# A change to a kernel

A Trainium2 kernel in raw Bass. Each change is traced through the code before it is run; then its result is given, and at the end why.

## The inputs

From the reference program:

~~~python
D_MODEL = 1024
BATCH = 1
SEQ = 256
DEPTH = 2
GRID_W = 64
NA_HEADS = 16
NA_HEAD_DIM = D_MODEL // NA_HEADS
WIN_H = 8
WIN_W = 16
GQA_Q_HEADS = 16
GQA_KV_HEADS = 4
GQA_HEAD_DIM = D_MODEL // GQA_Q_HEADS
ROPE_THETA = 10000.0
Q_BLOCK = 128
D_FF = D_MODEL * 7 // 2
N_EXPERTS = 8
TOP_K = 2
EPS = 1e-6
N_EVEN = (DEPTH + 1) // 2
N_ODD = DEPTH // 2
kernel_name = "hybrid_natten_axial_gqa_moe_encoder"
_drawn_inputs = setup_inputs
def setup_inputs(seed: int = 0) -> dict:
    key = jax.random.key(seed)
    ks = jax.random.split(key, 16)
    f32 = jnp.float32
    D = D_MODEL
    nq = GQA_Q_HEADS * GQA_HEAD_DIM
    nkv = GQA_KV_HEADS * GQA_HEAD_DIM
    def w(k, shape, fan_in):
        return jax.random.normal(k, shape, f32) * (fan_in ** -0.5)
    return {
        "x": jax.random.normal(ks[0], (BATCH, SEQ, D), f32),
        "norm_g": 1.0 + 0.05 * jax.random.normal(ks[1], (DEPTH, 4, D), f32),
        "na_w_qkv": w(ks[2], (N_EVEN, D, 3 * NA_HEADS * NA_HEAD_DIM), D),
        "na_rpb": 0.02 * jax.random.normal(ks[3], (N_EVEN, NA_HEADS, 2 * WIN_H - 1, 2 * WIN_W - 1), f32),
        "na_w_o": w(ks[4], (N_EVEN, NA_HEADS * NA_HEAD_DIM, D), NA_HEADS * NA_HEAD_DIM),
        "gqa_w_qkv": w(ks[5], (N_ODD, D, nq + 2 * nkv), D),
        "gqa_q_norm": 1.0 + 0.05 * jax.random.normal(ks[6], (N_ODD, GQA_HEAD_DIM), f32),
        "gqa_k_norm": 1.0 + 0.05 * jax.random.normal(ks[7], (N_ODD, GQA_HEAD_DIM), f32),
        "gqa_w_o": w(ks[8], (N_ODD, nq, D), nq),
        "ffn_w_gate": w(ks[9], (N_EVEN, D, D_FF), D),
        "ffn_w_up": w(ks[10], (N_EVEN, D, D_FF), D),
        "ffn_w_down": w(ks[11], (N_EVEN, D_FF, D), D_FF),
        "moe_w_router": w(ks[12], (N_ODD, D, N_EXPERTS), D),
        "moe_w_gate": w(ks[13], (N_ODD, N_EXPERTS, D, D_FF), D),
        "moe_w_up": w(ks[14], (N_ODD, N_EXPERTS, D, D_FF), D),
        "moe_w_down": w(ks[15], (N_ODD, N_EXPERTS, D_FF, D), D_FF),
    }
def setup_inputs(seed=0):
    import zlib
    import numpy as np
    out = dict(_drawn_inputs(seed))
    spreads = {}
    factors = {}
    for name, (base, spread) in spreads.items():
        noise = np.random.default_rng([zlib.crc32(name.encode()), seed]).standard_normal(out[name].shape)
        drawn = base * np.exp(spread * noise) if base else spread * noise
        out[name] = __import__('jax').numpy.asarray(drawn.astype(out[name].dtype))
    for name, factor in factors.items():
        out[name] = (out[name] * factor).astype(out[name].dtype)
    return out
~~~

## The kernel

This version passes the check below. Parts that the changes do not touch are left out, as marked.

~~~python
from contextlib import ExitStack
import numpy as np
import concourse.bass as bass
from concourse import mybir
F32 = mybir.dt.float32
F32R = mybir.dt.float32r
I32 = mybir.dt.int32
ACT = mybir.ActivationFunctionType
ALU = mybir.AluOpType
AX = mybir.AxisListType
P = 128
D = 1024
SEQ = 256
T = SEQ // P
KC = D // P
# ... lines 16 to 22 left out
D_FF = D * 7 // 2
E = 8
# ... lines 25 to 29 left out
NORM_HEADS = HEADS + KV_HEADS
MASKED = -1e30
COLS = 512
# ... lines 33 to 39 stand in the diff
O0 = Q0 + 2 * (3 * D // COLS)
F0 = O0 + 2 * (D // COLS)
Q1 = F0 + FFN_PIECES
O1 = Q1 + 2 * (QKV1 // COLS)
J0 = O1 + 2 * (D // COLS)
JOB_COLS = E + 1
C_IDENT, C_BEFORE, C_ONES, C_IOTA = 0, P, 2 * P, 3 * P
C_TRI = C_IOTA + SEQ
C_COS = C_TRI + E * E
C_SIN = C_COS + T * HD
C_ALL = C_SIN + T * HD
def constants():
# ... lines 52 to 56 left out
    c[:, C_TRI:C_TRI + E * E] = np.tril(np.ones((E, E)), -1).reshape(1, -1)
# ... lines 58 to 71 left out
def encoder_kernel(nc, x, norm_g, na_w_qkv, na_rpb, na_w_o, gqa_w_qkv, gqa_q_norm, gqa_k_norm, gqa_w_o,
# ... lines 73 to 75 left out
    with ctx:
        def sb(name, shape, dt=F32, scope=None):
            return (scope or ctx).enter_context(nc.sbuf_tensor(name, shape, dt))
# ... lines 79 to 84 left out
        nrm = sb("nrm", [P, T, D])
        act_hi = sb("act_hi", [P, KC, SEQ], F32R)
        act_lo = sb("act_lo", [P, KC, SEQ], F32R)
        gain = sb("gain", [P, 2, D])
        cst = sb("cst", [P, C_ALL])
        wr = sb("wr", [P, KC, E])
# ... lines 91 to 94 left out
        part, meansq, std, rstd = (small[:, 4 * i:4 * i + 2] for i in range(4))
# ... lines 96 to 120 left out
        layer1.close()
        attn.close()
        ffn = ExitStack()
        hid = sb("hid", [P, T, COLS], F32, ffn)
        sil = sb("sil", [P, T, COLS], F32, ffn)
        hT_hi = sb("hT_hi", [P, 2, T, PK * P], F32R, ffn)
        hT_lo = sb("hT_lo", [P, 2, T, PK * P], F32R, ffn)
        tok_hi = sb("tok_hi", [P, T, D], F32R, ffn)
        tok_lo = sb("tok_lo", [P, T, D], F32R, ffn)
        y_sb = sb("y_sb", [P, D], F32, ffn)
        routing = ExitStack()
        fT = sb("fT", [P, KC, SEQ], F32, routing)
        routing.close()
        second = ExitStack()
# ... lines 135 to 140 stand in the diff
        pick_gT = sb("pick_gT", [P, T, P], F32, ffn)
        logit = sb("logit", [P, T, E], F32, ffn)
        pair = sb("pair", [P, T, E, E], F32, ffn)
        pair2 = sb("pair2", [P, T, E, E], F32, ffn)
        chosen = sb("chosen", [P, T, E], F32, ffn)
        gate = sb("gate", [P, T, E], F32, ffn)
        pos = sb("pos", [P, T, E], F32, ffn)
        r8 = sb("r8", [P, 6, E], F32, ffn)
        r1 = sb("r1", [P, 16], F32, ffn)
        prod8 = sb("prod8", [P, T, E], F32, ffn)
# ... lines 151 to 153 left out
        wide = sb("wide", [P, E], I32, ffn)
        ffn.close()
        ps = ctx.enter_context(nc.psum_tensor("ps", [P, 8, COLS], F32))
        landed = [sem(f"piece_landed_{i}") for i in range(RAW)]
        hi_ready, lo_ready, piece_used = sem("hi_ready"), sem("lo_ready"), sem("piece_used")
        x_in, cst_in, gain_in = [sem("x_in_0"), sem("x_in_1")], sem("cst_in"), [sem("gain_in_0"), sem("gain_in_1")]
        bias_in, bias_masked, qk_gain_in, wr_in = sem("bias_in"), sem("bias_masked"), sem("qk_gain_in"), sem("wr_in")
        ident_in, gain_used = sem("ident_in"), sem("gain_used")
        sumsq_ready, meansq_ready, std_ready = sem("sumsq_ready"), sem("meansq_ready"), sem("std_ready")
        nrm_ready, nrm_turned, act_hi_ready, act_ready = (
            sem("nrm_ready"), sem("nrm_turned"), sem("act_hi_ready"), sem("act_ready"))
        h_ready, tile0_done, scaled_ready = sem("h_ready"), sem("tile0_done"), sem("scaled_ready")
# ... lines 166 to 175 left out
        tok_hi_ready, tok_ready, fT_ready, logits_ready = (
            sem("tok_hi_ready"), sem("tok_ready"), sem("fT_ready"), sem("logits_ready"))
        logits_kept, logits_exp, chosen_ready, pos_ready, wide_ready = (
            sem("logits_kept"), sem("logits_exp"), sem("chosen_ready"), sem("pos_ready"), sem("wide_ready"))
        cur_ready, pick_ready, gathered, x_hi_ready, x_ready = (
            sem("cur_ready"), sem("pick_ready"), sem("gathered"), sem("x_hi_ready"), sem("x_ready"))
        pick_turned, pickT_ready, y_kept, scattered, y_added = (
            sem("pick_turned"), sem("pickT_ready"), sem("y_kept"), sem("scattered"), sem("y_added"))
        pick2_ready, gathered2, x2_hi_ready, x2_ready, pick2_turned, pick2T_ready = (
            sem("pick2_ready"), sem("gathered2"), sem("x2_hi_ready"), sem("x2_ready"), sem("pick2_turned"),
# ... lines 186 to 225 left out
        PRODUCTS = {1: (O0, 0, F0), 3: (Q1 - 2, 4, Q1), 5: (O1, 0, J0)}
# ... lines 227 to 245 left out
        def _(sp):
            def load(n, src, job=0):
                if not isinstance(n, int) or n >= RAW or not isinstance(job, int):
                    sp.wait_ge(lo_ready, job * FFN_PIECES + n - RAW + 1)
# ... lines 250 to 260 left out
            for t in range(T):
                sp.wait_ge(h_ready, 4 * T - T + t + 1)
# ... lines 263 to 265 left out
        def _(pool):
            def load_gain(k):
# ... lines 268 to 270 left out
                pool.dma_start(gain[:, k % 2, :], g.to_broadcast([P, D])).then_inc(gain_in[k % 2], 16)
# ... lines 272 to 281 left out
            for a in range(2):
# ... lines 283 to 288 left out
                pool.wait_ge(bias_masked, 2 * a + 1)
                pool.affine_select(out=b[:, :, WIN_W:], in_=b[:, :, WIN_W:], compare_op=ALU.is_ge, fill=MASKED,
                                   base=WIN_W // 2 - 1 - WIN_W + GRID_W - 1, pattern=[[0, rows], [-1, edge]],
                                   channel_multiplier=-1).then_inc(bias_masked, 1)
            pool.dma_start(cst[:, P:], consts[:, P:]).then_inc(cst_in, 16)
            for k in range(2, 5):
                load_gain(k)
            for i, g in enumerate((gqa_q_norm, gqa_k_norm)):
                pool.dma_start(qk_gain[:, i, :], g.to_broadcast([P, HD])).then_inc(qk_gain_in, 16)
            for k in range(5, 8):
                load_gain(k)
            pool.dma_start(wr[:], moe_w_router[0].rearrange("(b p) e -> p b e", p=P)).then_inc(wr_in, 16)
        @block.scalar
        def _(act):
            split_at = [0]
            def split_until(end, job=None):
                for n in range(split_at[0], end):
                    base = 0 if job is None else job
                    act.wait_ge(landed[n % RAW], (base * (FFN_PIECES // RAW) + n // RAW + 1) * 16)
                    if n >= SPLIT:
                        act.wait_ge(piece_used, base * FFN_PIECES + n - SPLIT + 1)
                    act.activation(w_hi[:, n % SPLIT], raw[:, n % RAW], ACT.Copy).then_inc(hi_ready, 1)
                split_at[0] = end
# ... lines 312 to 317 left out
            def square_h(k, t):
# ... lines 319 to 321 left out
                else:
                    act.wait_ge(h_ready, T * (k // 2) - T + t + 1)
                act.activation(junk[:], h[:, t, :], ACT.Square, accum_out=sumsq[:, t, 0:1]).then_inc(sumsq_ready, 1)
            def square_product(k, t, j):
# ... lines 326 to 328 left out
                act.activation(junk[:, 0:COLS], ps[:, PRODUCTS[k][1] + 2 * t + j, :], ACT.Square,
                               accum_out=sumsq[:, t, j:j + 1]).then_inc(sumsq_ready, 1)
            def keep_turned(k, t):
                act.wait_ge(nrm_turned, T * (k // 2) + t + 1)
                bank = TURN_BANK[k] + 2 * t
                act.activation(act_hi[:, :, t * P:(t + 1) * P],
                               ps[:, bank:bank + 2, :].rearrange("p b (c n) -> p (b c) n", c=4), ACT.Copy
                               ).then_inc(act_hi_ready, 1)
            def norms(k):
                after = PRODUCTS[k][2]
                act.preload_act_table(ACT.Sqrt)
                if k == 3:
                    split_until(after + 1)
                square_product(k, 0, 0)
                if k != 3:
                    square_product(k, 1, 0)
                    split_until(after + 1)
                square_product(k, 0, 1)
                root(k, 0)
                square_h(k + 1, 0)
                root(k + 1, 0)
# ... lines 350 to 369 stand in the diff
                        act.activation(dst, src, ACT.Copy).then_inc(s["o_hi_ready"], 1)
                    if u < units:
# ... lines 372 to 380 left out
                    if 1 <= u <= units:
                        act.wait_ge(s["probs_turned"], u)
                        if u >= 3:
                            act.wait_ge(s["o_ready"], u - 2)
# ... lines 385 to 390 stand in the diff
                    last = first_piece(s) + 3
                    split_until(base + last + 3, job)
                    act.wait_ge(piece_used, pieces + (base + last + 1))
                    act.activation(sil[:], ps[:, 0:4:2, :], ACT.Silu).then_inc(s_of["silu"], 1)
                    if s > 0:
                        split_until(base + min(last + 4, FFN_PIECES), job)
                    act.wait_ge(s_of["turned"], steps + s + 1)
                    act.activation(hT_hi[:, s % 2], ps[:, 0:4:2, :], ACT.Copy).then_inc(s_of["hT_hi"], 1)
                split_until(base + FFN_PIECES, job)
# ... lines 400 to 403 left out
            for t in range(T):
                keep_turned(0, t)
                split_until(t + 1)
            for j in range(6):
                split_until(min(Q0 + 2 * j + 2 + 2, O0))
                act.wait_ge(piece_used, Q0 + 2 * j + 2)
                b = 4 * (j % 2)
                if j < 4:
# ... lines 412 to 416 left out
                    else:
                        act.activation(kT[:, chunks, :], ps[:, b:b + 4, 0:SEQ], ACT.Copy).then_inc(qkv_kept[0], 1)
# ... lines 419 to 429 left out
            def keep_heads(j):
# ... lines 431 to 433 left out
                act.activation(dst.rearrange("p c (t n) -> p c t n", t=T), src, ACT.Copy).then_inc(heads_kept, 1)
            for j in range(3):
                heads = KV_HEADS if j == 0 else 8
                split_until(min(Q1 + 2 * j + 4, O1))
                act.wait_ge(piece_used, Q1 + 2 * j + 2)
# ... lines 439 to 443 left out
                act.activation(qkv[:, :, c0:c0 + COLS], ps[:, 2 * j:2 * j + 2, :], ACT.Copy).then_inc(qkv_kept[1], 1)
# ... lines 445 to 449 left out
            keep_heads(2)
            attention(1, O1)
# ... lines 452 to 464 stand in the diff
            act.preload_act_table(ACT.Silu)
            def keep_gathered(j, bank=6):
                act.wait_ge(gathered, j + 1)
                act.activation(slots(act_hi, 0), gathered_in(bank), ACT.Copy).then_inc(x_hi_ready, 1)
            def start_job(j):
                split_at[0] = J0 + SPLIT if isinstance(j, int) else J0
# ... lines 471 to 477 stand in the diff
                start_job(j)
                act.sem_inc(pick2T_ready, 1)
                act.sem_inc(x2_hi_ready, 1)
                for s in range(STEPS):
                    split_until(J0 + 6 * s + (4 if s else 6), j)
                    act.wait_ge(piece_used, j * FFN_PIECES + (J0 + first_piece(s) + 4))
                    act.activation(sil[:, 0, :], ps[:, 2 * (s % 2), :], ACT.Silu).then_inc(fj["silu"], 1)
                    split_until(J0 + min(6 * s + 8, FFN_PIECES), j)
# ... lines 486 to 493 stand in the diff
                act.activation(pick_gT2[:], ps[:, 1, 0:T * P].rearrange("p (t n) -> p t n", t=T), ACT.Copy
                               ).then_inc(pick2T_ready, 1)
                act.wait_ge(gathered2, j + 1)
                act.activation(slots(act_hi, 1), gathered_in(6), ACT.Copy).then_inc(x2_hi_ready, 1)
                swiglu_both_tiles(J0, fj, j)
# ... lines 499 to 505 stand in the diff
            with act.Fori(1, E) as j:
                by_width(act, j, wide_job, narrow_job)
            act.preload_act_table(ACT.Sqrt)
            for t in range(T):
                free_junk(7, t, 0)
                act.wait_ge(y_added, E * T + t + 1)
                act.activation(junk[:], nrm[:, t, :], ACT.Square, accum_out=sumsq[:, t, 0:1]).then_inc(sumsq_ready, 1)
                root(7, t)
        @block.vector
        def _(dve):
            split_at = [0]
            links = [0]
            def link(ins):
                links[0] += 1
                ins.then_inc(dve_chain, 1)
                dve.wait_ge(dve_chain, links[0])
            def split_until(end, job=None):
                for n in range(split_at[0], end):
                    base = 0 if job is None else job
                    dve.wait_ge(hi_ready, base * FFN_PIECES + n + 1)
                    dve.tensor_tensor(w_lo[:, n % SPLIT], raw[:, n % RAW], w_hi[:, n % SPLIT].bitcast(F32),
                                      ALU.subtract).then_inc(lo_ready, 1)
                split_at[0] = end
# ... lines 529 to 539 left out
            def normalise(k, t):
                inverse(k, t)
                dve.scalar_tensor_tensor(nrm[:, t, :], h[:, t, :], rstd[:, t:t + 1], gain[:, 0, :],
                                         ALU.mult, ALU.mult).then_inc(nrm_ready, 1)
            def keep_turned(k, t):
# ... lines 545 to 547 left out
                dve.tensor_tensor(act_lo[:, :, tok], ps[:, bank:bank + 2, :].rearrange("p b (c n) -> p (b c) n", c=4),
                                  act_hi[:, :, tok].bitcast(F32), ALU.subtract).then_inc(act_ready, 1)
            def norms(k):
                n, bank, after = PRODUCTS[k]
                def scale(t, j):
                    dve.wait_ge(sumsq_ready, SUMS[k, t, j])
                    cols = slice(j * COLS, (j + 1) * COLS)
                    dve.tensor_tensor(nrm[:, t, cols], ps[:, bank + 2 * t + j, :], gain[:, 1, cols], ALU.mult
                                      ).then_inc(scaled_ready, 1)
                    if j == 0:
                        link(dve.tensor_scalar(part[:, t:t + 1], sumsq[:, t, 0:1], 1.0 / D, EPS, ALU.mult, ALU.add))
                def add(t, beside=lambda: None):
# ... lines 560 to 564 left out
                    dve.wait_ge(scaled_ready, 2 * T * (k // 2) + done)
                    dve.scalar_tensor_tensor(h[:, t, :], nrm[:, t, :], rstd[:, t:t + 1], h[:, t, :],
                                             ALU.mult, ALU.add).then_inc(h_ready, 1)
                    dve.wait_ge(h_ready, T * (k // 2) + t + 1)
                dve.wait_ge(gain_in[1], 16 * (k // 2 + 1))
                dve.wait_ge(gain_in[0], 16 * ((k + 1) // 2 + 1))
                if k == 3:
                    split_until(after + 1)
                scale(0, 0)
                if k != 3:
                    scale(1, 0)
                    split_until(after + 1)
                add(0)
                mean_square(k + 1, 0)
                normalise(k + 1, 0)
# ... lines 580 to 586 stand in the diff
                dve.sem_inc(gain_used, 2)
                split_until(after + SPLIT)
                if k != 5:
                    keep_turned(k + 1, 1)
            def attention(i, following):
# ... lines 592 to 598 stand in the diff
                        banks = ps[:, 2 * (u % 2):2 * (u % 2) + 2, :]
                        if i == 0:
                            if u >= 2:
                                dve.wait_ge(s["probs_turned"], u - 1)
                            for q in range(4):
                                par, b = q // 2, q % 2
                                link_max = dve.tensor_tensor_reduce(
                                    sc[:, u % 2, q, :], banks[:, par, b * SEQ:(b + 1) * SEQ],
                                    bias[:, 4 * a + par + 2 * b, 2 - 2 * t:6 - 2 * t, :].rearrange("p i n -> p (i n)"),
                                    1.0, -3e38, ALU.add, ALU.max, pmax[:, u % 2, q:q + 1])
                            link_max.then_inc(s["biased"], 1)
                            dve.wait_ge(s["biased"], u + 1)
                            dve.tensor_scalar(nmax[:, u % 2, :], pmax[:, u % 2, :], -1.0, None, ALU.mult
# ... lines 612 to 615 left out
                    if 1 <= u <= units:
                        half = (u - 1) % 2
                        dve.wait_ge(s["exp_ready"], u)
                        link(dve.reciprocal(rsums[:, half, :], psums[:, half, :]))
                        for q in range(4):
                            last = dve.tensor_scalar(sc[:, half, q, :], sc[:, half, q, :], rsums[:, half, q:q + 1],
                                                     None, ALU.mult)
                        last.then_inc(s["probs_ready"], 1)
                    if u >= 3:
                        dve.wait_ge(s["o_hi_ready"], u - 2)
# ... lines 626 to 631 stand in the diff
                for g, scale in enumerate((HD ** -0.5, 1.0)):
                    for t in range(T):
                        cos = cst[:, C_COS + t * HD:C_COS + (t + 1) * HD]
# ... lines 635 to 637 left out
                        link(dve.scalar_tensor_tensor(qk_cos[:, g, t, :], cos, scale, qk_gain[:, g, :],
                                                      ALU.mult, ALU.mult))
                        for b in range(2):
                            link(dve.scalar_tensor_tensor(swapped[:, :, b, :], sin[:, :, b, :], scale,
                                                          other[:, :, 1 - b, :], ALU.mult, ALU.mult))
            def rotate_heads(j):
# ... lines 644 to 650 left out
                link(dve.tensor_reduce(head_ss[:, j, :, 0:n], rb, AX.X, ALU.add))
                dve.tensor_scalar(head_ms[:, j, :, 0:n], head_ss[:, j, :, 0:n], 1.0 / HD, EPS, ALU.mult, ALU.add
# ... lines 653 to 674 left out
            def swiglu_both_tiles(base, s_of, job=None):
                steps = 0 if job is None else job * STEPS
                for s in range(STEPS):
# ... lines 678 to 680 left out
                    dve.tensor_tensor(hid[:], sil[:], ps[:, 1:4:2, :], ALU.mult).then_inc(s_of["hid"], 1)
# ... lines 682 to 694 left out
            dve.wait_ge(nrm_ready, T)
            dve.sem_inc(gain_used, 1)
            for t in range(T):
                keep_turned(0, t)
                split_until(t + 1)
            split_until(O0)
            dve.wait_ge(bias_masked, 4)
            attention(0, O0)
            split_until(F0)
# ... lines 704 to 707 left out
            for j in range(3):
                split_until(min(Q1 + 2 * j + 4, O1))
                rotate_heads(j)
# ... lines 711 to 716 stand in the diff
            tri = cst[:, C_TRI:C_TRI + E * E]
            lj = logit[:].unsqueeze(2).to_broadcast([P, T, E, E])
            le = logit[:].unsqueeze(3).to_broadcast([P, T, E, E])
            dve.tensor_tensor(pair[:], lj, le, ALU.is_gt)
            link(dve.tensor_tensor(pair2[:], lj, le, ALU.is_equal))
            link(dve.tensor_tensor(pair2[:].rearrange("p t e j -> p t (e j)"), pair2[:].rearrange("p t e j -> p t (e j)"),
                                   tri.unsqueeze(1).to_broadcast([P, T, E * E]), ALU.mult))
            link(dve.tensor_tensor(pair[:], pair[:], pair2[:], ALU.add))
            link(dve.tensor_reduce(prod8[:], pair[:], AX.X, ALU.add))
# ... lines 726 to 728 left out
            link(dve.tensor_tensor(gate[:], gate[:], chosen[:], ALU.mult))
            link(dve.tensor_reduce(r1[:, 2:2 + T], gate[:], AX.X, ALU.add))
            link(dve.reciprocal(r1[:, 4:4 + T], r1[:, 2:2 + T]))
            for t in range(T):
                link(dve.tensor_scalar(job_gate[:, t, 0:E], gate[:, t, :], r1[:, 4 + t:5 + t], None, ALU.mult))
            dve.wait_ge(pos_ready, 1)
            link(dve.scalar_tensor_tensor(pos[:], ps[:, 1, 0:T * E].rearrange("p (t e) -> p t e", t=T), 1.0,
                                          chosen[:], ALU.add, ALU.mult))
            dve.tensor_scalar(wide[:], ps[:, 1, T * E:(T + 1) * E], float(P), None, ALU.is_gt).then_inc(wide_ready, 1)
            dve.tensor_scalar(job_pos[:, :, 0:E], pos[:], -1.0, None, ALU.add)
            dve.memset(job_pos[:, :, E:JOB_COLS], -1.0)
            link(dve.memset(job_gate[:, :, E:JOB_COLS], 0.0))
            def one_hot(first_slot, ready):
                iota = cst[:, C_IOTA + first_slot:C_IOTA + first_slot + P]
# ... lines 743 to 748 stand in the diff
                if used is not None:
                    dve.wait_ge(used, j)
# ... lines 751 to 754 left out
                one_hot(0, pick_ready)
            def keep_gathered(j, bank=6):
                dve.wait_ge(x_hi_ready, j + 1)
# ... lines 758 to 765 stand in the diff
                first = isinstance(j, int)
                split_at[0] = J0 + SPLIT if first else J0
                split_until(J0 + SPLIT, j)
                if not first:
                    dve.wait_ge(y_added, T * j)
                    add_outputs(j - 1)
            def narrow_job(j):
                start_job(j)
                dve.sem_inc(pick2_ready, 4)
                dve.sem_inc(x2_ready, 1)
                for s in range(STEPS):
                    split_until(J0 + 6 * s + (4 if s else 6), j)
                    dve.wait_ge(fj["silu"], j * STEPS + s + 1)
                    dve.tensor_tensor(hid[:, 0, :], sil[:, 0, :], ps[:, 2 * (s % 2) + 1, :], ALU.mult
                                      ).then_inc(fj["hid"], 1)
                    if s == STEPS - 1:
                        build_pick(j + 1, pick_turned)
                    split_until(J0 + min(6 * s + 8, FFN_PIECES), j)
                    dve.wait_ge(fj["hT_hi"], j * STEPS + s + 1)
                    dve.tensor_tensor(hT_lo[:, 0, 0, :], ps[:, 2 * (s % 2), :], hT_hi[:, 0, 0, :].bitcast(F32),
                                      ALU.subtract).then_inc(fj["hT"], 1)
                keep_gathered(j + 1)
            def wide_job(j):
                start_job(j)
                dve.wait_ge(pick_turned, j + 1)
                one_hot(P, pick2_ready)
                dve.wait_ge(x2_hi_ready, j + 1)
                dve.tensor_tensor(slots(act_lo, 1), gathered_in(6), slots(act_hi.bitcast(F32), 1), ALU.subtract
                                  ).then_inc(x2_ready, 1)
# ... lines 795 to 804 stand in the diff
                dve.memset(nrm[:, t, :], 0.0).then_inc(y_added, 1)
            keep_gathered(0)
            by_width(dve, 0, wide_job, narrow_job)
            with dve.Fori(1, E) as j:
                by_width(dve, j, wide_job, narrow_job)
            dve.wait_ge(y_added, E * T)
# ... lines 811 to 821 stand in the diff
                wh, wl = w_hi[:, slot, b, :], w_lo[:, slot, b, :]
                pe.matmul(out, hi, wh, start=start, stop=False)
                pe.matmul(out, hi, wl, start=False, stop=False)
                return pe.matmul(out, lo, wh, start=False, stop=stop)
            def take(n, job=None):
                pe.wait_ge(lo_ready, (0 if job is None else job * FFN_PIECES) + n + 1)
            def turn_norm(k, t):
                if k == 0 and t == 0:
                    pe.wait_ge(ident_in, 16)
                pe.wait_ge(nrm_ready, T * (k // 2) + t + 1)
                for c in range(KC):
                    ins = pe.transpose(ps[:, TURN_BANK[k] + 2 * t + c // 4, (c % 4) * P:(c % 4 + 1) * P],
                                       nrm[:, t, c * P:(c + 1) * P], ident)
                ins.then_inc(nrm_turned, 1)
            def token_blocks(n, half, t, bank):
                for b in range(PK):
                    c = PK * half + b
                    tok = slice(t * P, (t + 1) * P)
                    last = product(ps[:, bank, :], act_hi[:, c, tok], act_lo[:, c, tok], n % SPLIT, b,
                                   c == 0, c == KC - 1)
                return last
            def two_pieces(n, banks, job=None):
                for half in range(2):
# ... lines 845 to 847 left out
                    last.then_inc(piece_used, 1)
            def two_pieces_turning(n, banks, k):
                turn_norm(k, 0)
                pe.wait_ge(act_ready, T * (k // 2) + 1)
                for t in range(T):
# ... lines 853 to 855 left out
                    for half in range(2):
# ... lines 857 to 859 left out
                        if t == 1:
                            last.then_inc(piece_used, 1)
            def output_product(n):
                two_pieces(n, lambda t: 2 * t)
                for t in range(T):
                    for half in range(2):
# ... lines 866 to 868 left out
                        if t == 1:
                            last.then_inc(piece_used, 1)
# ... lines 871 to 922 left out
            def swiglu_both_tiles(base, s_of, first_gate, first_up, job=None):
                steps = 0 if job is None else job * STEPS
                for s in range(STEPS):
# ... lines 926 to 933 left out
                    if s >= 1:
# ... lines 935 to 937 left out
                        last.then_inc(piece_used, 1)
# ... lines 939 to 943 left out
                    if s >= 1:
# ... lines 945 to 947 left out
                        last.then_inc(piece_used, 1)
# ... lines 949 to 951 left out
            for j in range(4):
                if j >= 2:
                    pe.wait_ge(qkv_kept[0], j - 1)
                for half in range(2):
# ... lines 956 to 966 left out
                    last.then_inc(piece_used, 1)
# ... lines 968 to 976 left out
            for t in range(T):
                for half in range(2):
# ... lines 979 to 982 left out
                    last.then_inc(tile0_done if t == 0 else piece_used, 1)
# ... lines 984 to 1005 left out
            attention(1, lambda head: head // 4,
                      lambda c, head: qkv[:, c, v_at + (head // 4) * HD:v_at + (head // 4 + 1) * HD],
# ... lines 1008 to 1018 stand in the diff
            last.then_inc(logits_ready, 1)
            pe.wait_ge(chosen_ready, 1)
            before, ones = cst[:, C_BEFORE:C_BEFORE + P], cst[:, C_ONES:C_ONES + P]
            pe.matmul(ps[:, 1, 0:E], before, chosen[:, 0, :], start=True, stop=True)
            pe.matmul(ps[:, 1, E:2 * E], ones, chosen[:, 0, :], start=True, stop=False)
            pe.matmul(ps[:, 1, E:2 * E], before, chosen[:, 1, :], start=False, stop=True)
            pe.matmul(ps[:, 1, 2 * E:3 * E], ones, chosen[:, 0, :], start=True, stop=False)
            pe.matmul(ps[:, 1, 2 * E:3 * E], ones, chosen[:, 1, :], start=False, stop=True).then_inc(pos_ready, 1)
            def gather_slots(banks, signal):
                for c in range(KC):
                    o = ps[:, banks[c // 4], (c % 4) * P:(c % 4 + 1) * P]
                    for t in range(T):
                        pe.matmul(o, tok_hi[:, t, c * P:(c + 1) * P], pick[:, t, :], start=(t == 0), stop=False)
                        last = pe.matmul(o, tok_lo[:, t, c * P:(c + 1) * P], pick[:, t, :], start=False,
# ... lines 1033 to 1041 stand in the diff
            def scatter(parts):
                for t, bank in enumerate((4, 2)):
                    for half in range(2):
                        for i, (to_token, y) in enumerate(parts):
# ... lines 1046 to 1052 stand in the diff
                pe.sem_inc(pick2_turned, 1)
                for s in range(STEPS):
                    n = J0 + first_piece(s)
                    q = 2 * (s % 2)
                    if s == 1:
                        pe.wait_ge(y_added, T * j + T)
                    for m in range(4):
# ... lines 1060 to 1062 left out
                        token_blocks(n + m, m % 2, 0, q + m // 2).then_inc(piece_used, 1)
                        if m == 1 and s >= 1:
                            turn_hidden(j, s - 1)
                    if s >= 1:
                        pe.wait_ge(fj["hT"], j * STEPS + s)
                        for half in range(2):
                            take(n + 4 + half, j)
                            down_blocks(n + 4 + half, s - 1, half, 0, 0, 4).then_inc(piece_used, 1)
                turn_hidden(j, STEPS - 1)
                gather(j + 1)
                pe.wait_ge(fj["hT"], j * STEPS + STEPS)
                for half in range(2):
# ... lines 1075 to 1092 stand in the diff
                        token_blocks(n + half, half, 1, 2).then_inc(piece_used, 1)
                pe.wait_ge(x_ready, j + 1)
                swiglu_both_tiles(J0, fj, first_gate, lambda: pe.wait_ge(pick2T_ready, j + 1), j)
                pe.wait_ge(fj["hT"], j * STEPS + STEPS)
                gather(j + 1, (1, 3))
                for half in range(2):
                    n = J0 + FFN_PIECES - 2 + half
                    take(n, j)
                    for t in range(T):
# ... lines 1102 to 1110 stand in the diff
                    last = pe.transpose(ps[:, 2 * (s % 2), b * P:(b + 1) * P], hid[:, 0, b * P:(b + 1) * P], ident)
# ... lines 1112 to 1118 stand in the diff
                by_width(pe, j, wide_job, narrow_job)
_INS = ["x", "norm_g", "na_w_qkv", "na_rpb", "na_w_o", "gqa_w_qkv", "gqa_q_norm", "gqa_k_norm", "gqa_w_o",
        "ffn_w_gate", "ffn_w_up", "ffn_w_down", "moe_w_router", "moe_w_gate", "moe_w_up", "moe_w_down"]
def kernel(**inputs):
# ... lines 1123 to 1132 left out
    args.append(nc.dram_tensor("out_0", (1, SEQ, D), F32, kind="ExternalOutput").ap())
# ... lines 1134 to 1136 left out
~~~

## The check

Each version is built for the chip and then run in the instruction-level simulator with its race detector on. The run must end, and the outputs must be finite and agree with the reference within bounds. A version can fail by a data race, a semaphore race, a deadlock, NaN or inf, wrong values, a read of memory that it has not written, or a refusal by the build. The simulator fills memory that was never written with NaN and refuses most reads of bytes that still belong to an earlier tile.

## Change 1, to the kernel above

~~~diff
--- before.py
+++ after.py
@@ -33,7 +33,6 @@
 PK = 4
 RAW = 6
 SPLIT = 3
-SPLIT_UNIT = 3
 STEPS = D_FF // COLS
 FFN_PIECES = 6 * STEPS
 Q0 = 0
@@ -135,6 +134,9 @@
         y_sb2 = sb("y_sb2", [P, D], F32, second)
         pick_gT2 = sb("pick_gT2", [P, T, P], F32, second)
         second.close()
+        last = ExitStack()
+        scaled_sum = sb("scaled_sum", [P, T, D], F32, last)
+        last.close()
         ffn.enter_context(nc.sbuf_tensor("under_fT", [P, KC, SEQ], F32))
         pick = sb("pick", [P, T, P], F32R, ffn)
         pick_g = sb("pick_g", [P, T, P], F32, ffn)
@@ -350,20 +352,31 @@
                 if k == 3:
                     square_product(k, 1, 0)
                 square_product(k, 1, 1)
-                if k != 5:
+                if k == 5:
+                    keep_fT(0)
+                else:
                     keep_turned(k + 1, 0)
                 root(k, 1)
-                split_until(after + 2)
+                if k != 5:
+                    split_until(after + 2)
                 square_h(k + 1, 1)
                 root(k + 1, 1)
+                if k == 5:
+                    keep_fT(1)
                 split_until(after + SPLIT)
                 if k != 5:
                     keep_turned(k + 1, 1)
+            def keep_fT(t):
+                act.wait_ge(nrm_turned, T * 3 + t + 1)
+                act.activation(fT[:, :, t * P:(t + 1) * P],
+                               ps[:, 4 + 2 * t:6 + 2 * t, :].rearrange("p b (c n) -> p (b c) n", c=4), ACT.Copy
+                               ).then_inc(fT_ready, 1)
+                act.wait_ge(nrm_ready, T * 3 + t + 1)
+                act.activation(tok_hi[:, t, :], nrm[:, t, :], ACT.Copy).then_inc(tok_hi_ready, 1)
             def attention(i, following):
                 s = att[i]
                 units = 2 * HEADS // 4
                 for u in range(units + 3):
-                    split_until(max(following, min(following + u - SPLIT_UNIT, following + SPLIT)))
                     if u >= 3:
                         act.wait_ge(s["o_ready"], u - 2)
                         dst, src = outputs(i, u - 3, act_hi)
@@ -385,6 +398,8 @@
                         act.activation(pT[:, (u - 1) % 2].rearrange("p a n -> p (a n)"),
                                        ps[:, 4:6, :].rearrange("p b n -> p (b n)"), ACT.Copy
                                        ).then_inc(s["pT_ready"], 1)
+                    if u < SPLIT:
+                        split_until(following + u + 1)
             def swiglu_both_tiles(base, s_of, job=None):
                 pieces, steps = (0, 0) if job is None else (job * FFN_PIECES, job * STEPS)
                 for s in range(STEPS):
@@ -452,13 +467,6 @@
             split_until(J0)
             norms(5)
             act.preload_act_table(ACT.Exp)
-            for t in range(T):
-                act.wait_ge(nrm_turned, T * 3 + t + 1)
-                act.activation(fT[:, :, t * P:(t + 1) * P],
-                               ps[:, 4 + 2 * t:6 + 2 * t, :].rearrange("p b (c n) -> p (b c) n", c=4), ACT.Copy
-                               ).then_inc(fT_ready, 1)
-            for t in range(T):
-                act.activation(tok_hi[:, t, :], nrm[:, t, :], ACT.Copy).then_inc(tok_hi_ready, 1)
             act.wait_ge(logits_kept, 1)
             for t in range(T):
                 act.activation(gate[:, t, :], logit[:, t, :], ACT.Exp, bias=r1[:, t:t + 1]).then_inc(logits_exp, 1)
@@ -471,7 +479,7 @@
                 split_until(J0 + SPLIT, j)
                 act.wait_ge(pick_turned, j + 1)
                 if not isinstance(j, int):
-                    act.wait_ge(scattered, j)
+                    act.wait_ge(scattered, T * j)
                 act.activation(pick_gT[:], ps[:, 1, 0:T * P].rearrange("p (t n) -> p t n", t=T), ACT.Copy
                                ).then_inc(pickT_ready, 1)
             def narrow_job(j):
@@ -486,8 +494,10 @@
                     act.wait_ge(fj["turned"], j * STEPS + s + 1)
                     act.activation(hT_hi[:, 0, 0, :], ps[:, 2 * (s % 2), :], ACT.Copy).then_inc(fj["hT_hi"], 1)
                 keep_gathered(j + 1)
-                act.wait_ge(piece_used, j * FFN_PIECES + (J0 + FFN_PIECES))
-                act.activation(y_sb[:], ps[:, 4:6, :].rearrange("p b n -> p (b n)"), ACT.Copy).then_inc(y_kept, 1)
+                for half in range(2):
+                    act.wait_ge(piece_used, j * FFN_PIECES + (J0 + FFN_PIECES - 1 + half))
+                    act.activation(y_sb[:, half * COLS:(half + 1) * COLS], ps[:, 4 + half, :], ACT.Copy
+                                   ).then_inc(y_kept, 1)
             def wide_job(j):
                 start_job(j)
                 act.wait_ge(pick2_turned, j + 1)
@@ -499,7 +509,7 @@
                 keep_gathered(j + 1, 1)
                 act.wait_ge(piece_used, j * FFN_PIECES + (J0 + FFN_PIECES))
                 act.activation(y_sb[:], ps[:, 4:6, :].rearrange("p b n -> p (b n)"), ACT.Copy)
-                act.activation(y_sb2[:], ps[:, 6:8, :].rearrange("p b n -> p (b n)"), ACT.Copy).then_inc(y_kept, 1)
+                act.activation(y_sb2[:], ps[:, 6:8, :].rearrange("p b n -> p (b n)"), ACT.Copy).then_inc(y_kept, 2)
             keep_gathered(0)
             act.wait_ge(wide_ready, 1)
             by_width(act, 0, wide_job, narrow_job)
@@ -580,7 +590,8 @@
                 if k == 3:
                     scale(1, 0)
                 add(1, lambda: k != 5 and keep_turned(k + 1, 0))
-                split_until(after + 2)
+                if k != 5:
+                    split_until(after + 2)
                 mean_square(k + 1, 1)
                 normalise(k + 1, 1)
                 dve.wait_ge(nrm_ready, T * ((k + 1) // 2 + 1))
@@ -592,7 +603,6 @@
                 s = att[i]
                 units = 2 * HEADS // 4
                 for u in range(units + 3):
-                    split_until(max(following, min(following + u - SPLIT_UNIT, following + SPLIT)))
                     if u < units:
                         a, t = u // 2, u % 2
                         dve.wait_ge(s["scores_ready"], u + 1)
@@ -626,6 +636,8 @@
                         lo, src = outputs(i, u - 3, act_lo)
                         hi, _ = outputs(i, u - 3, act_hi.bitcast(F32))
                         dve.tensor_tensor(lo, src, hi, ALU.subtract).then_inc(s["o_split"], 1)
+                    if 1 <= u <= SPLIT:
+                        split_until(following + u)
             def head_tables():
                 dve.wait_ge(cst_in, 16)
                 dve.wait_ge(qk_gain_in, 32)
@@ -711,6 +723,10 @@
             attention(1, O1)
             split_until(J0)
             norms(5)
+            for t in range(T):
+                dve.wait_ge(tok_hi_ready, t + 1)
+                dve.tensor_tensor(tok_lo[:, t, :], nrm[:, t, :], tok_hi[:, t, :].bitcast(F32), ALU.subtract
+                                  ).then_inc(tok_ready, 1)
             dve.wait_ge(logits_ready, 1)
             link(dve.tensor_copy(logit[:], ps[:, 0, 0:T * E].rearrange("p (t e) -> p t e", t=T)))
             dve.tensor_reduce(r1[:, 0:T], logit[:], AX.X, ALU.max, negate=True).then_inc(logits_kept, 1)
@@ -743,6 +759,7 @@
                 for t in range(T):
                     dve.tensor_scalar(pick[:, t, :], iota, cur[:, 0, t:t + 1], None, ALU.is_equal
                                       ).then_inc(ready, 1)
+                for t in range(T):
                     dve.tensor_scalar(pick_g[:, t, :], iota, cur[:, 0, t:t + 1], cur[:, 1, t:t + 1],
                                       ALU.is_equal, ALU.mult).then_inc(ready, 1)
             def build_pick(j, used=None):
@@ -758,8 +775,8 @@
                 dve.tensor_tensor(slots(act_lo, 0), gathered_in(bank), slots(act_hi.bitcast(F32), 0),
                                   ALU.subtract).then_inc(x_ready, 1)
             def add_outputs(j):
-                dve.wait_ge(scattered, j + 1)
                 for t, b in enumerate((4, 2)):
+                    dve.wait_ge(scattered, T * j + (t + 1))
                     dve.tensor_tensor(nrm[:, t, :], nrm[:, t, :],
                                       ps[:, b:b + 2, :].rearrange("p b n -> p (b n)"), ALU.add).then_inc(y_added, 1)
             def start_job(j):
@@ -795,10 +812,6 @@
                 swiglu_both_tiles(J0, fj, j)
                 keep_gathered(j + 1, 1)
             build_pick(0)
-            for t in range(T):
-                dve.wait_ge(tok_hi_ready, t + 1)
-                dve.tensor_tensor(tok_lo[:, t, :], nrm[:, t, :], tok_hi[:, t, :].bitcast(F32), ALU.subtract
-                                  ).then_inc(tok_ready, 1)
             dve.wait_ge(nrm_turned, 4 * T)
             dve.wait_ge(tok_ready, T)
             for t in range(T):
@@ -811,11 +824,14 @@
             add_outputs(E - 1)
             dve.wait_ge(gain_in[1], 16 * 4)
             for t in range(T):
+                dve.wait_ge(y_added, (E + 1) * T - T + t + 1)
+                dve.tensor_tensor(scaled_sum[:, t, :], nrm[:, t, :], gain[:, 1, :], ALU.mult).then_inc(scaled_ready, 1)
+            for t in range(T):
                 mean_square(7, t)
                 inverse(7, t)
-                link(dve.scalar_tensor_tensor(nrm[:, t, :], nrm[:, t, :], rstd[:, t:t + 1], gain[:, 1, :],
-                                              ALU.mult, ALU.mult))
-                dve.tensor_tensor(h[:, t, :], h[:, t, :], nrm[:, t, :], ALU.add).then_inc(h_ready, 1)
+                dve.wait_ge(scaled_ready, 2 * T * 3 + t + 1)
+                dve.scalar_tensor_tensor(h[:, t, :], scaled_sum[:, t, :], rstd[:, t:t + 1], h[:, t, :],
+                                         ALU.mult, ALU.add).then_inc(h_ready, 1)
         @block.tensor
         def _(pe):
             def product(out, hi, lo, slot, b, start, stop):
@@ -1008,11 +1024,10 @@
                       last_heads)
             pe.wait_ge(att[1]["o_split"], 8)
             output_product(O1)
+            pe.wait_ge(wr_in, 16)
             for t in range(T):
                 turn_norm(6, t)
-            pe.wait_ge(wr_in, 16)
-            pe.wait_ge(fT_ready, T)
-            for t in range(T):
+                pe.wait_ge(fT_ready, t + 1)
                 for c in range(KC):
                     last = pe.matmul(ps[:, 0, t * E:(t + 1) * E], fT[:, c, t * P:(t + 1) * P], wr[:, c, :],
                                      start=(c == 0), stop=(c == KC - 1))
@@ -1033,9 +1048,10 @@
                                          stop=(t == T - 1))
                 last.then_inc(signal, 1)
             def gather(j, banks=(6, 7)):
-                pe.wait_ge(pick_ready, 4 * j + 4)
+                pe.wait_ge(pick_ready, 4 * j + T)
                 gather_slots(banks, gathered)
-            def turn_pick(signal):
+            def turn_pick(signal, ready, j):
+                pe.wait_ge(ready, 4 * j + 4)
                 for t in range(T):
                     last = pe.transpose(ps[:, 1, t * P:(t + 1) * P], pick_g[:, t, :], ident)
                 last.then_inc(signal, 1)
@@ -1046,7 +1062,7 @@
                             last = pe.matmul(ps[:, bank + half, :], to_token[:, t, :],
                                              y[:, half * COLS:(half + 1) * COLS],
                                              start=(i == 0), stop=(i == len(parts) - 1))
-                last.then_inc(scattered, 1)
+                    last.then_inc(scattered, 1)
             def narrow_job(j):
                 pe.wait_ge(x_ready, j + 1)
                 pe.sem_inc(gathered2, 1)
@@ -1075,18 +1091,18 @@
                     n = J0 + FFN_PIECES - 2 + half
                     take(n, j)
                     down_blocks(n, STEPS - 1, half, 0, 0, 4).then_inc(piece_used, 1)
-                pe.wait_ge(y_kept, j + 1)
+                pe.wait_ge(y_kept, 2 * j + 2)
                 scatter([(pick_gT, y_sb)])
-                turn_pick(pick_turned)
+                turn_pick(pick_turned, pick_ready, j + 1)
             def wide_job(j):
                 def first_gate(n):
                     for half in range(2):
                         take(n + half, j)
                         token_blocks(n + half, half, 0, 0)
-                    pe.wait_ge(pick2_ready, 4 * j + 4)
+                    pe.wait_ge(pick2_ready, 4 * j + T)
                     gather_slots((6, 7), gathered2)
                     pe.wait_ge(pickT_ready, j + 1)
-                    turn_pick(pick2_turned)
+                    turn_pick(pick2_turned, pick2_ready, j)
                     pe.wait_ge(y_added, T * j + T)
                     pe.wait_ge(x2_ready, j + 1)
                     for half in range(2):
@@ -1102,9 +1118,9 @@
                         last = down_blocks(n, STEPS - 1, half, (STEPS - 1) % 2, t, 4 + 2 * t)
                     last.then_inc(piece_used, 1)
                 pe.wait_ge(x_ready, j + 2)
-                pe.wait_ge(y_kept, j + 1)
+                pe.wait_ge(y_kept, 2 * j + 2)
                 scatter([(pick_gT, y_sb), (pick_gT2, y_sb2)])
-                turn_pick(pick_turned)
+                turn_pick(pick_turned, pick_ready, j + 1)
             def turn_hidden(j, s):
                 pe.wait_ge(fj["hid"], j * STEPS + s + 1)
                 for b in range(PK):
@@ -1112,7 +1128,7 @@
                 last.then_inc(fj["turned"], 1)
             pe.wait_ge(tok_ready, T)
             gather(0)
-            turn_pick(pick_turned)
+            turn_pick(pick_turned, pick_ready, 0)
             pe.wait_ge(wide_ready, 1)
             by_width(pe, 0, wide_job, narrow_job)
             with pe.Fori(1, E) as j:
~~~

### Trace

1. The hunks in order.
 - `SPLIT_UNIT` is removed.
 - A new scope `last` holds `scaled_sum` [P, T, D] F32, opened and closed after `second`, before `under_fT`.
 - ACT `norms`: for k == 5, `keep_fT(t)` replaces the later fT/tok_hi loops, and `split_until(after + 2)` is skipped.
 - ACT and DVE `attention`: the split moves to the end of the unit.
 - ACT `start_job`: the wait on `scattered` becomes `T * j`.
 - Narrow `y_sb` copy in halves, `y_kept` +2 per job; wide `y_kept` +2.
 - DVE: tok_lo moves ahead of the logits; `one_hot` is reordered; `add_outputs` waits per tile; the tail uses `scaled_sum` and `scaled_ready`.
 - PE: router per tile; `gather` waits for `4j+T`; `turn_pick` gets its own wait; `scatter` increments per tile; `y_kept` waits for `2j+2`.

2. Split pieces in attention. ACT at u = 0, 1, 2 calls `split_until(following + u + 1)`; DVE at u = 1, 2, 3 calls `split_until(following + u)`. Both reach following+3 = following+SPLIT, as the old range did at u = 6 (`min(following + 3, ...)`). ACT for n >= SPLIT waits `piece_used` >= n-2: pieces following-3..following-1 must be used. For i = 0, following = O0 and PE's QKV products, which consume O0-1, precede attention on PE. For u = 0, n = O0 needs piece_used >= O0-2.
 Could PE need an ACT result of attention before releasing those pieces? ACT reaches u = 0's end after issuing exp for u = 0. The QKV1 loop has `act.wait_ge(piece_used, Q1 + 2 * j + 2)` with j up to 2, so Q1+6 = O1 is reached before attention 1: closed. For attention 0, the loop j in 0..5 waits up to Q0+12 = O0: closed too.

3. DVE in attention: at u = 1 DVE waits `hi_ready` for following+1, which ACT gives at the end of its u = 0. ACT at u = 0 needs DVE's biased/nmax of u = 0, issued earlier. ACT's u = 1 needs probs_turned 1, which needs DVE's probs_ready 1, given earlier in DVE's u = 1. No cycle. The raw slot release through `lo_ready` in `load` keeps its order.

4. `norms(5)`, after = J0. Does PE's `turn_norm(6, 0)` get its data? DVE: add(0), normalise(6,0), nrm_ready 3*2+1 = 7. PE turns tile 0 into `ps[:, TURN_BANK[6] + ...]`; ACT reads banks 4+2t as before, so TURN_BANK[6] = 4 on the unchanged reader. ACT order: square_product(5,1,1), keep_fT(0) waiting nrm_turned 7 and nrm_ready 7, root(5,1), square_h(6,1), root(6,1), keep_fT(1).
 DVE's `add(1, beside)` needs root(5,1), which ACT gives after keep_fT(0). keep_fT(0) needs only DVE's normalise(6,0), which is before add(1). No cycle.

5. Banks during that window: product 5 lies in banks 0..3 (PRODUCTS[5] bank 0). Now PE, after turn_norm(6,0) and `fT_ready >= 1`, runs the tile 0 router matmuls into `ps[:, 0, 0:8]`. Bank 0 holds product tile 0 half 0, read by DVE `scale(0,0)` and by ACT `square_product(5,0,0)`. Are those complete? The ACT one precedes keep_fT(0) on ACT's queue; DVE's scale(0,0) waited for its sumsq_ready, and DVE's add(0) waited scaled_ready, then h_ready, then normalise, nrm_ready 7. PE waits nrm_ready 7. Those reads are done. Bank 1 to 3 are untouched. With t = 1, `start=(c == 0)` at columns 8:16 clears the bits in bank 0, not the data of the finished tile 0 group; that matches the Trainium skill's statement on PSUM.

6. Is fT's memory free at tile 0 time? fT shares addresses with the `second` scope and now `last`, and `under_fT` reserves the same 8192 bytes. fT [P,8,256] F32 is 8 KiB per partition; `scaled_sum` [P,2,1024] F32 is 8192 bytes, the same. But ffn overlays attn/layer1 memory: fT lies over attention buffers, and tok_hi as well. Attention 1's last readers: act_hi gets o, `o_split` 8 precedes output_product on PE, and ACT's writes come after square_product, dependent on that product. The PE readers of qkv/pT ended before output_product in PE order, and the product's completion is observed through piece_used. DVE's last attention reads precede o_split. Closed. tok_hi gets the same ordering.

7. tok_lo on DVE: after norms(5), waits `tok_hi_ready` t+1, with nrm written earlier by DVE and waited on through `dve.wait_ge(nrm_ready, T * ((k + 1) // 2 + 1))` = 8. The memset of nrm later waits `tok_ready >= T` and nrm_turned 8; ACT's tok_hi read is covered through tok_hi_ready. ACT's Exp preload follows; `act.wait_ge(logits_kept, 1)` stands. DVE then waits logits_ready, which PE gives from fT_ready 2. ACT's keep_fT(1) is before its `split_until(after + SPLIT)`. J0's splits on ACT need piece_used through J0, given by output_product(O1). Fine. DVE's `split_until(after + SPLIT)` waits for hi_ready, which ACT supplies after keep_fT(1), and keep_fT(1) needs nrm_ready 8, issued before. Fine.

8. `pick_ready`: one_hot increments T for pick then T for pick_g. The wait at `4j+2` can be met only by the pick increments of job j, in-order DVE completions. Those increments come from one engine, so +1s land in order; job j+1's pick build needs the earlier gather used. In narrow jobs `dve.sem_inc(pick2_ready, 4)` maintains 4 per job. pick write hazard: the next build rewrites pick after `build_pick(j + 1, pick_turned)`, wait pick_turned >= j+1 (`dve.wait_ge(used, j)` with j+1). pick_turned of job j comes after gather(j) on PE, in order: closed. In wide, pick2_ready `4j+T` for gather, `4j+4` for turn; fine.

9. `y_kept`: narrow PE waits 2j+2 = both halves. ACT half 0 reads bank 4 after piece_used FFN_PIECES-1, while PE writes bank 5 for half 1: different banks. `y_sb` rewrite at job j: ACT's start_job waits scattered >= T*j, all scatters of j-1. Scatter tile 0 (banks 4,5) runs after both halves are kept. DVE add_outputs tile 0 reads banks 4,5 after scattered 2j+1 while PE writes banks 2,3: distinct. PE's next use of bank 2: `if s == 1: pe.wait_ge(y_added, T*j+T)`. Bank 1's turn_pick is read by ACT behind its wait on `pick_turned`, and PE rewrites the bank only behind `pickT_ready`.

10. Tail: y_added initial memsets give 2, then E*2 more: 18 total. ACT waits `E*T+t+1` = 17, 18; DVE waits (9)*2-2+t+1 = 17, 18. scaled_ready: through norms k = 1,3,5, four each = 12; the tail waits 2*2*3+t+1 = 13, 14: right. `scaled_sum` over y_sb2/pick_gT2: PE's last reads of those are in scatter, observed by scattered 16 before add_outputs(E-1) ends. ACT's writes there precede. The nrm is read concurrently by ACT and DVE, no writer. `h` in place is elementwise on equal addresses; store waits h_ready 4T-T+t+1 = 7, 8. The h_ready count 6 before: consistent. rstd from `inverse(7, t)` precedes it with a wait on scaled_ready in between, not on rstd. `inverse`'s body is left out, but `normalise` uses rstd straight after `inverse`, so it ends linked.

11. Gain slot 1 for the tail: gain_in[1] waited at 64, unchanged. The name `last` in the outer scope is an ExitStack; inner functions assign local `last`. In the tensor block, `last` is assigned there too. Harmless.

12. Riskiest access: the tile 0 router matmul into bank 0, closed by the nrm_ready 7 wait behind DVE's add(0), with ACT's square_product ordered by sumsq. Second: scaled_sum over the second scope, closed by scattered 16. Every count agrees, so the forecast is a pass.

Verdict before the run: it passes the check (chance of passing: 77 in 100).

### Result

The version deadlocked.

~~~text
DeadlockException: Deadlock detected!
simulate(): machine quiescent with 9 timeline(s) still parked — deadlock:
  Core 0: DVE waits for ACT, ACT waits for PE, PE waits for PL, PL waits for DVE.
  The program has branches, so an instruction said to be still to come may never run.
  Core 0: DVE is stuck at I-2668 (Reciprocal, kernel.py:549): std_ready (Sem122) is 12 and must be >= 13. ACT I-1053 (Activation, kernel.py:316) would add 1, but comes 2 instructions after I-1049, where ACT is stuck; 3 more instructions would add to it.
  Core 0: ACT is stuck at I-1049 (Activation, kernel.py:371): nrm_turned (Sem124) is 6 and must be >= 7. PE I-6014 (Matmult, kernel.py:849) would add 1, but comes 8 instructions after I-6006, where PE is stuck; 1 more instruction would add to it.
  Core 0: PE is stuck at I-6006 (EventSemaphore, just before kernel.py:849): wr_in (Sem117) is 0 and must be >= 16. PL I-517 (DMACopy, kernel.py:302) would add 16, but comes 1 instruction after I-516, where PL is stuck.
  Core 0: PL is stuck at I-516 (DMACopy, kernel.py:273): gain_used (Sem119) is 5 and must be >= 6. DVE I-2680 (EventSemaphore, just before kernel.py:536) would add 2, but comes 7 instructions after I-2668, where DVE is stuck.
  Core 0: SP is stuck at I-238 (DMACopy, kernel.py:252): lo_ready (Sem107) is 69 and must be >= 70. DVE I-2682 
~~~

## Trying a fix

The message shows a ring. PE waits for wr_in 16 before turn_norm(6, 0); ACT, in keep_fT(0), waits for nrm_turned 7, which that turn would give. DVE waits for std_ready 13 from ACT. Pool, in the last load_gain, waits for gain_used 6 but sees 5, with the wr load next in its queue. The sixth count comes from DVE's `dve.sem_inc(gain_used, 2)` in norms(5), after normalise(6, 1). The change set this off by hoisting `pe.wait_ge(wr_in, 16)` above the turns. The SP line is cut off; its lo_ready 70 is downstream, since DVE splits later. The wr load must not depend on norms(5). Queuing it before the loads of gains 5 to 7 supplies that and keeps the router of tile 0 early; moving PE's wait down would still tie it to DVE's release. No other printed wait on a DMA was hoisted above the turns.

~~~diff
--- before.py
+++ after.py
@@ -298,7 +298,7 @@
             for i, g in enumerate((gqa_q_norm, gqa_k_norm)):
                 pool.dma_start(qk_gain[:, i, :], g.to_broadcast([P, HD])).then_inc(qk_gain_in, 16)
+            pool.dma_start(wr[:], moe_w_router[0].rearrange("(b p) e -> p b e", p=P)).then_inc(wr_in, 16)
             for k in range(5, 8):
                 load_gain(k)
-            pool.dma_start(wr[:], moe_w_router[0].rearrange("(b p) e -> p b e", p=P)).then_inc(wr_in, 16)
         @block.scalar
         def _(act):
~~~

wr now needs only the gain loads through 4, which earlier norms release, so PE can turn tile 0 and ACT, DVE and Pool follow. wr has its own buffer outside the overlaid scopes and one load, so space and the count of 16 are unchanged. The remaining risk is a fault the deadlock hid: tile 0's router writing bank 0 during norms(5), the job counts of scattered and y_kept, or scaled_sum in the tail. Their printed orders agree. Chance of passing: 82 in 100.

The patched version passed the check.

The run confirms that the new queue order breaks the ring and lets the kernel pass; it was not run on a chip. The patch cures the fault and gives up no part of the change. "must not depend on norms(5)" is too strong: by the printed order, a wait just after turn_norm(6, 0) would also break the ring. "needs only the gain loads through 4" is false: Pool's bias_masked waits precede it too. That earlier norms release those loads rests on a left-out wait.

## Why change 1 failed

The deciding rule is that an instruction queue is in order and passes no unsatisfied wait; the cycle itself comes from the message and the code. Before the change, both turns preceded the wait on wr and ACT kept fT after norms(5), so ACT reached its roots without PE's turns. The Trainium skill's page "Debugging Trainium Hangs" lists unsatisfiable semaphore waits as a cause, so a chip would hang too (not run).

The trace in hindsight. Step 4 went wrong. It says "PE turns tile 0 into" its bank and ends "No cycle", after testing only ACT against DVE. It took PE to be free once `nrm_ready` reached 7. Its sentence "keep_fT(0) needs only DVE's normalise(6,0)" is false, since `keep_fT(0)` also waits for PE's turn. Step 7 leaves out the same edge: `keep_fT(1)` needs `nrm_turned` 8 from PE as well as `nrm_ready` 8. Step 1 reduces the hunk with the moved wait to "router per tile", and no step asks who fills `wr`.

The printed Pool code answers it. Gain has two halves, `gain[:, k % 2, :]`, so gain 7 must follow the reading of gain 5 in `norms(5)`, which `gain_used` reports only after `add(1)`. The wait in `load_gain` is not printed, but the two halves and the semaphore imply it, and the message shows Pool stuck there with `gain_used` at 5 and 6 needed.

Step 11 looked at `gain_in[1]` from the reader's side alone. Step 12's "Every count agrees" therefore covered no count that Pool waits on. The remaining counts, such as `scattered` 16 and `scaled_ready` 13 and 14, recount correctly, and the patched version passed with them unchanged. The trace named no fault.

To carry over. When a wait on a DMA is moved ahead of work that other engines newly depend on, follow the issuing queue back from that DMA, and check whether an earlier instruction there waits on those same engines, directly or through another engine, as Pool here waits on DVE, which waits on ACT.
